# A change to a kernel

A Trainium2 kernel in raw Bass. Each change is traced through the code before it is run; then its result is given, and at the end why.

## The inputs

From the reference program:

~~~python
D_MODEL = 1024
BATCH = 1
SEQ = 512
DEPTH = 2
CTX_LEN = 256
GRID_W = 64
HEAD_DIM = 64
GLA_HEADS = 4
GLA_DK = 32
GLA_DV = 64
GLA_RANK = 16
GLA_TAU = 16.0
GLA_CHUNK = 64
NAT_HEADS = 4
NAT_WIN_ROWS = 8
NAT_WIN_COLS = 16
SWA_Q_HEADS = 8
SWA_KV_HEADS = 2
SWA_WINDOW = 128
SWA_BLOCK = SWA_WINDOW
ROPE_BASE = 10000.0
N_EXPERTS = 16
EXPERT_FF = 1024
CAPACITY_FACTOR = 2
NORM_EPS = 1e-6
GLA_WIDTH = GLA_HEADS * GLA_DV
NAT_WIDTH = NAT_HEADS * HEAD_DIM
SWA_WIDTH = SWA_Q_HEADS * HEAD_DIM
MIX_WIDTH = GLA_WIDTH + NAT_WIDTH + SWA_WIDTH
KV_WIDTHS = (GLA_HEADS * GLA_DK, GLA_WIDTH, GLA_RANK, GLA_RANK, NAT_WIDTH, NAT_WIDTH, SWA_KV_HEADS * HEAD_DIM, SWA_KV_HEADS * HEAD_DIM)
Q_WIDTHS = (GLA_HEADS * GLA_DK, GLA_WIDTH, NAT_WIDTH, SWA_WIDTH)
KV_WIDTH = sum(KV_WIDTHS)
IN_WIDTH = KV_WIDTH + sum(Q_WIDTHS)
kernel_name = 'hybrid_dit_gla_natten_swa_ecmoe'
_drawn_inputs = setup_inputs
def setup_inputs(seed: int = 0) -> dict:
    key = jax.random.key(seed)
    ks = jax.random.split(key, 18)
    def nrm(k, shape, scale):
        return jax.random.normal(k, shape, jnp.float32) * scale
    return {
        'x': nrm(ks[0], (BATCH, SEQ, D_MODEL), 1.0),
        'c': nrm(ks[1], (BATCH, D_MODEL), 1.0),
        'ctx': nrm(ks[2], (BATCH, CTX_LEN, D_MODEL), 1.0),
        'c_ctx': nrm(ks[3], (D_MODEL,), 1.0),
        'w_mod': nrm(ks[4], (DEPTH, D_MODEL, 6 * D_MODEL), 0.5 * D_MODEL ** -0.5),
        'b_mod': nrm(ks[5], (DEPTH, 6 * D_MODEL), 0.02),
        'norm_gains': 1.0 + nrm(ks[6], (DEPTH, 4, D_MODEL), 0.05),
        'w_in': nrm(ks[7], (DEPTH, D_MODEL, IN_WIDTH), D_MODEL ** -0.5),
        'w_out': nrm(ks[8], (DEPTH, MIX_WIDTH, D_MODEL), MIX_WIDTH ** -0.5),
        'gla_a_up': nrm(ks[9], (DEPTH, 2, GLA_RANK, GLA_HEADS * GLA_DK), GLA_RANK ** -0.5),
        'gla_a_bias': 1.0 + nrm(ks[10], (DEPTH, 2, GLA_HEADS * GLA_DK), 0.5),
        'gla_norm': 1.0 + nrm(ks[11], (DEPTH, GLA_DV), 0.05),
        'nat_rpb': nrm(ks[12], (DEPTH, NAT_HEADS, 2 * NAT_WIN_ROWS - 1, 2 * NAT_WIN_COLS - 1), 0.02),
        'swa_sink': nrm(ks[13], (DEPTH, SWA_Q_HEADS), 0.5),
        'w_router': nrm(ks[14], (DEPTH, D_MODEL, N_EXPERTS), D_MODEL ** -0.5),
        'w_gate': nrm(ks[15], (DEPTH, N_EXPERTS, D_MODEL, EXPERT_FF), D_MODEL ** -0.5),
        'w_up': nrm(ks[16], (DEPTH, N_EXPERTS, D_MODEL, EXPERT_FF), D_MODEL ** -0.5),
        'w_down': nrm(ks[17], (DEPTH, N_EXPERTS, EXPERT_FF, D_MODEL), EXPERT_FF ** -0.5),
    }
def setup_inputs(seed=0):
    import zlib
    import numpy as np
    out = dict(_drawn_inputs(seed))
    spreads = {}
    factors = {'nat_rpb': 8.0, 'swa_sink': 8.0}
    for name, (base, spread) in spreads.items():
        noise = np.random.default_rng([zlib.crc32(name.encode()), seed]).standard_normal(out[name].shape)
        drawn = base * np.exp(spread * noise) if base else spread * noise
        out[name] = __import__('jax').numpy.asarray(drawn.astype(out[name].dtype))
    for name, factor in factors.items():
        out[name] = (out[name] * factor).astype(out[name].dtype)
    return out
~~~

## The kernel

This version passes the check below. Parts that the changes do not touch are left out, as marked.

~~~python
import concourse.bass as bass
from concourse import mybir
from contextlib import ExitStack
P = 128
D = 1024
KC = D // P
LAT, CTX = 512, 256
TOK = LAT + CTX
NLT, NCT = LAT // P, CTX // P
NT = NLT + NCT
DEPTH = 2
GRID_W = 64
NAT_H, SWA_H, GLA_H = 4, 8, 4
# ... lines 14 to 17 left out
NAT_PARTS = [[(0, 0, 128), (192, 128, 64)], [(0, 64, 256)], [(0, 192, 256)], [(0, 320, 128), (192, 448, 64)]]
HD = 64
# ... lines 20 to 26 left out
SCALE = HD ** -0.5
# ... lines 28 to 33 left out
MOD_EARLY = 4
CTX_PAIRS = NCT * (NAT_H + SWA_H) // 2
ATT_ENDS = [CTX_PAIRS // 2, CTX_PAIRS]
MOD_GLA = [[4, 5], [22, 23]]
MOD_ATT = list(range(6, 18))
MOD_ROUTE = list(range(18, 22))
MOD_GROUPS = [(0, 4), (4, 6), (6, 12), (12, 18), (18, 22), (22, 24)]
IN_AT = [MOD_EARLY, 0]
OUT_AT = [IN_AT[0] + IN_UNITS + len(MOD_GLA[0]) + len(MOD_ATT), 0]
FFN_AT = [OUT_AT[0] + OUT_UNITS + len(MOD_ROUTE), 0]
IN_AT[1] = FFN_AT[0] + FFN_UNITS
OUT_AT[1] = IN_AT[1] + IN_UNITS + len(MOD_GLA[1])
FFN_AT[1] = OUT_AT[1] + OUT_UNITS
N_UNITS = FFN_AT[1] + FFN_UNITS
FFN_TURN = [FFN_AT[0] % RING, (FFN_AT[1] - FFN_UNITS) % RING]
def mod_at(n):
    if n < MOD_EARLY:
        return n
    for l in range(DEPTH):
        if n in MOD_GLA[l]:
            return IN_AT[l] + IN_UNITS + MOD_GLA[l].index(n)
    if n in MOD_ATT:
        return IN_AT[0] + IN_UNITS + len(MOD_GLA[0]) + MOD_ATT.index(n)
    return OUT_AT[0] + OUT_UNITS + MOD_ROUTE.index(n)
SHIFT = 2 * max(n1 - n0 - 1 for n0, n1 in MOD_GROUPS)
def mod_place(n):
    return n + 1
def mod_group(n):
    return next(g for g, (n0, n1) in enumerate(MOD_GROUPS) if n0 <= n < n1)
def lap(n):
    n -= FFN_UNITS if n >= FFN_AT[0] else 0
    return n % RING, n // RING
GK, GQ, NQ, NK, SK, SQ, AL = 0, 1, 2, 4, 6, 7, 11
NFM = 12
TM_GV, TM_NV, TM_SV, TM_GG = 0, 256, 512, 640
TMW = TM_GG + 256
C_ID, C_MF, C_MB, C_COS, C_SIN, C_ROT, C_HM, C_SUM = 0, 128, 256, 384, 896, 1408, 1536, 1540
CONSTS = C_SUM + NE
P_BMOD, P_GAIN, P_AUP, P_AB, P_GG, P_SINK = 0, 48, 80, 336, 338, 402
PARAMS = P_SINK + SWA_H
UPT = NAT_H + SWA_H
PER = {"z": 2, "z_out": 2, "softplus": 2, "scan": 12, "totc": 2, "ke_arg": 2, "ke_exp": 2, "ke": 2,
       "tot_exp": 1, "keT": 3, "keT_out": 1, "dSm": 10, "dS": 5, "state": 10, "rope": 5, "rot": 5,
       "q_arg": 6, "q_exp": 6, "qk": 6, "gla_ms": 1, "gla_rms": 1, "gate_silu": 1, "gate_gain": 2,
# ... lines 78 to 84 stand in the diff
          "h_t": (2 * KC, 6, 3, 5),
          "h_ctx": (2 * KC, 6, 3, 5),
          "gcol": (2, 2, 1, 1),
          "grow": (2, 2, 1, 1),
          "grow_out": (1, 1, 1, 1),
          "psq": (NT, NT, NLT, NLT),
          "rms": (NT, NT, 0, NLT),
          "y_used": (NT, NLT, NLT, NLT),
          "sq": (NT, NT, NT, NLT),
          "xn": (NT, NT, NT, NLT)}
ACT_K, DVE_K = (1, 2, 3, 4), (0, 5, 6, 7)
def before(name, l, half):
    return sum(PASSES[name][:2 * l + (half == "f")])
def bass_hybrid_dit(nc, x_all, cvec, consts, band_d, iotarow_d, params_d, nat_bias, wstream, xkeep, xn_lat, xn_ctx, acc_lat, acc_ctx, out):
    f32 = mybir.dt.float32
    u32 = mybir.dt.uint32
    ALU = mybir.AluOpType
    ACT = mybir.ActivationFunctionType
    AX = mybir.AxisListType.X
    V, S, T = nc.vector, nc.scalar, nc.tensor
    ctx = ExitStack()
    with ctx:
        def sb(name, n, dt=f32):
            return ctx.enter_context(nc.sbuf_tensor(name, [P, n], dt))
        ring = sb("ring", RING * UNIT)
        hT = sb("hT", KC * TOK)
        big = sb("big", NFM * TOK + NT * TMW)
        cst = sb("cst", CONSTS)
        prm = sb("prm", DEPTH * PARAMS)
        ones = sb("ones", P)
        modc = sb("modc", DEPTH * 96)
        cols = sb("cols", 2 * 2 * 2 * KC)
        gcol = sb("gcol", 2 * KC)
        router = sb("router", KC * 32)[:, :].rearrange("p (a b) -> p a b", a=KC)
        small = sb("small", 2 * 8 + 2 * 8 + 8 + 24 + 24)
        glao = sb("glao", NT * 256)
        work = sb("work", 10752)
        ps = ctx.enter_context(nc.psum_tensor("ps", [P, 8 * 512], f32))
        def bank(b, n=512, at=0):
            return ps[:, b * 512 + at:b * 512 + at + n]
        def v3(ap, a):
            return ap.rearrange("p (a b) -> p a b", a=a)
        ident = cst[:, C_ID:C_ID + P]
        X = v3(big[:, 0:NT * D], NT)
        GROW = v3(big[:, NT * D:NT * D + 2 * D], 2)
        XN = v3(big[:, 8 * D:8 * D + NT * D], NT)
        FM = v3(big[:, 0:NFM * TOK], NFM)
        TM = v3(big[:, NFM * TOK:], NT)
        NV_LAST = FM[:, AL, 0:2 * P]
        hTv = v3(hT[:, :], KC)
        ACC = v3(hT[:, :], NT)
        ringv = v3(ring[:, :], RING)
        slot = [ringv[:, j, :] for j in range(RING)] + [big[:, j * UNIT:(j + 1) * UNIT] for j in range(2)] + [big[:, 10 * D:14 * D]]
        colv = cols[:, :].rearrange("p (s w m k) -> p s w m k", s=2, w=2, m=2)
        modv = modc[:, :].rearrange("p (l n w) -> p l n w", l=DEPTH, w=2)
        ss = small[:, 0:12]
        rs = small[:, 16:16 + 12]
        gss = small[:, 40:64]
        grs = small[:, 64:88]
        def w(at, n):
            return work[:, at:at + n]
        CUM = [w(0, TOK), w(TOK, TOK)]
        E = [w((2 + i) * TOK, TOK) for i in range(6)]
        STATE = [v3(w(8 * TOK + d * NT * 256, NT * 256), NT) for d in range(2)]
        GX = 8 * TOK + 2 * NT * 256
        KET = v3(w(GX, 12 * P), 12)
        ROT = glao[:, 0:512]
        A_SB = [w(GX, 512), w(GX + 1024, 512)]
        A_TMP = w(GX + 512, 512)
        KW = 5 * P
        PR = [w(KW * i, KW) for i in range(4)]
        PTP = [v3(w(4 * KW + 2 * KW * i, 2 * KW), 2) for i in range(2)]
        BIAS = [w(8 * KW + 384 * i, 384) for i in range(4)]
        RBC = [w(8 * KW + 1536 + P * i, P) for i in range(2)]
# ... lines 159 to 165 stand in the diff
        CTMP = w(16, 16)
        silu_c = sb("silu_c", KC * 32 + SHIFT)
        CS32 = v3(silu_c[:, SHIFT:SHIFT + KC * 32], KC)
        nsink = sb("nsink", DEPTH * SWA_H)[:, :]
        masks = sb("masks", 4 * P, mybir.dt.bfloat16)
        band_lo, ident_lo = masks[:, 0:3 * P], masks[:, 3 * P:4 * P]
        AFM = sb("route_stats", 16)[:, :]
        at = [0]
        def take(n):
            at[0] += n
            assert at[0] <= 10752
            return w(at[0] - n, n)
        PT_L, PT_C = [take(512) for _ in range(2)], [take(256) for _ in range(2)]
        tokens_at = at[0]
        XST = take(KC * 2 * CW).rearrange("p (k e c) -> p k e c", k=KC, e=2)
        HT = v3(take(KC * CW), KC)
        HIDL, HIDC = take(512), take(512)
        SGL, SGC = glao[:, 0:512], glao[:, 512:1024]
        outputs_at = at[0]
        YL = [take(512) for _ in range(2)]
        context_at = at[0]
        YC = [take(512) for _ in range(2)]
        picked_at = at[0]
        take(2 * D)
        SQUARES, GAIN_X = w(tokens_at, D), w(tokens_at + D, D)
        GROW_F = [w(picked_at + D, D), w(picked_at, D)]
        RPART = w(outputs_at, TOK)
        COLS_L, PART, SROWS = v3(take(4 * PAIRS), 4), take(2), take(2 * NE)
        IOTAR = take(LAT)
        AFF = v3(take(2 * 80), 2)
        LOG = v3(take(NT * NE), NT)
        VALS = take(CAP_L)
        IDXW, VALW = take(P), take(P)
        IDXT, VALT, LATER, APART = take(48), take(48), take(NE), take(NE)
        AFT0, AFT1 = HIDL, HIDC
        idxu = sb("idxu", CAP_L, u32)
        rows_l, rows_c = sb("rows_l", PAIRS, u32), sb("rows_c", PAIRS, u32)
        add_l, add_c = sb("add_l", NE, u32), sb("add_c", NE, u32)
        XS, XSC = XN[:, 0, :], XN[0:64, 1, :]
        HALF = UNIT // 2
        halves = [(a[:, 0:HALF], a[:, HALF:UNIT]) for a in slot] + [(hT[:, 4 * D:6 * D], w(context_at, HALF))]
        X_CTX = v3(hT[:, 0:NCT * D], NCT)
        NORM = [big[:, NT * D + t * P:NT * D + (t + 1) * P] for t in range(NLT)] + [hT[:, (NCT * KC + c) * P:(NCT * KC + c + 1) * P] for c in range(NCT)]
        sems = {}
        def sem(name):
            if name not in sems:
                sems[name] = ctx.enter_context(nc.semaphore(name))
            return sems[name]
# ... lines 214 to 248 left out
        def units(l):
            out_ = []
            for ti, t in enumerate(tiles(l)):
                for kind, h in [("n", h) for h in range(NAT_H)] + [("s", h) for h in range(SWA_H)]:
                    out_.append((ti, t, kind, h))
# ... lines 254 to 258 left out
        def values(kind, h, key, local):
            if kind == "s":
                return TM[:, key, TM_SV + (h % 2) * HD:TM_SV + (h % 2 + 1) * HD]
            if local and key == NLT:
                return NV_LAST[:, h * HD:(h + 1) * HD]
            return TM[:, key, TM_NV + h * HD:TM_NV + (h + 1) * HD]
        def local_keys(t):
            if t >= NLT:
                return 0, 0
            a, b = max(t - 1, 0), min(t + 2, NLT)
            return a * P, (b - a) * P
        def pairs(l):
            return len(units(l)) // 2
        def kind_of(l, p):
            t, kind, h = units(l)[2 * p][1:]
            return t, kind, h, NAT_KEYS if kind == "n" and t < NLT else local_keys(t)[1]
# ... lines 275 to 284 left out
        def head_scores(p, nl):
            s0 = 1536 * (p % 2)
            if not nl:
                return ps[:, s0:s0 + 1024].rearrange("p (j c) -> p j c", j=2)[:, :, 0:CTX]
            a = s0 + 384 - nl
            return ps[:, a:a + 2 * (512 + nl)].rearrange("p (j c) -> p j c", j=2)[:, :, 0:nl + CTX]
        def key_order(l, p):
            t, kind, h, nl = kind_of(l, p)
            loc = [t, t + 1] if kind == "n" else [local_keys(t)[0] // P + j for j in range(nl // P)]
            if not nl:
                loc = []
            return [loc + [NLT, NLT + 1], ([NLT + 1, NLT] + loc) if nl else [NLT, NLT + 1]]
        T4, T5, PV, RT = bank(6), v3(bank(7, 256), 2), bank(7, P, 256), bank(7, P, 384)
        def stats(p):
            at_ = 8960 + 16 * (p % 4)
            return {n: w(at_ + 2 * i, 2) for i, n in enumerate(("max", "neg", "sum", "sink", "den", "recip"))}
# ... lines 301 to 387 left out
        def _(pool):
            pool.memset(silu_c[:, :], 0.0).then_inc(sem("pool_set"), 1)
            pool.dma_start(BAND, band_d).then_inc(sem("table_in"), 16)
            pool.wait_ge(sem("const_in"), 16)
            pool.wait_ge(sem("table_in"), 16)
            pool.tensor_copy(band_lo, BAND)
            pool.tensor_copy(ident_lo, ident).then_inc(sem("pool_set"), 1)
            pool.memset(router, 0.0)
            pool.memset(ones[:, :], 1.0).then_inc(sem("pool_set"), 1)
            zero = w(8 * TOK, D)
            pool.memset(zero, 0.0).then_inc(sem("acc_zero"), 1)
            pool.wait_ge(sem("acc_zero"), 1)
            pool.wait_ge(sem("proj"), n_items(0, 1))
            for t in range(NLT):
                pool.dma_start(acc_lat[2 * P * t:2 * P * (t + 1), :].rearrange("(p h) c -> p (h c)", h=2), zero).then_inc(sem("added"), 16)
            for t in range(NCT):
                pool.dma_start(acc_ctx[4 * P * t:4 * P * (t + 1), :].rearrange("(p h) c -> p (h c)", h=4), zero).then_inc(sem("added"), 16)
            for l in range(DEPTH):
                us = units(l)
                if l:
                    for t in range(NLT):
                        pool.wait_ge(sem("x_ready"), t + 1)
                        pool.dma_start(xkeep[t * P:(t + 1) * P, :], X[:, t, :]).then_inc(sem("x_saved"), 16)
                    pool.wait_ge(sem("x_saved"), 16 * (NT + NLT))
                pool.wait_ge(sem("gate_silu"), 1 + l * PER["gate_silu"])
                pool.wait_ge(sem("param_in"), 16)
                g0, n = l * PARAMS + P_GG, width(l) // P
                gates = TM[:, 0:n, TM_GG:TMW].rearrange("p t (h v) -> p t h v", h=GLA_H)
                pool.tensor_tensor(gates, gates, prm[:, g0:g0 + DV].unsqueeze(1).unsqueeze(1).broadcast_to([P, n, GLA_H, DV]), ALU.mult)\
                    .then_inc(sem("gate_gain"), 1)
                pool.wait_ge(sem("gate_gain"), 1 + l * PER["gate_gain"])
                def nat_bias_in(q):
                    t, kind, h, nl = kind_of(l, q)
                    for j in range(2):
                        n = h + j
                        pool.dma_start(BIAS[n % 4][:, 0:nl], nat_bias[l, t, n, :, 0:nl]).then_inc(sem(f"bias{n % 4}"), 16)
                nat = [q for q in range(pairs(l)) if kind_of(l, q)[1] == "n" and is_lat(l, q)]
                nt = width(l) // P
                pool.wait_ge(sem("o"), nt + l * PER["o"])
                nat_bias_in(nat[0])
                nat_bias_in(nat[1])
                pool.wait_ge(sem("gla_recip"), 1 + l)
                heads = v3(glao[:, 0:nt * 256], 4 * nt)
                pool.tensor_tensor(heads, heads, grs[:, 0:4 * nt].unsqueeze(2).broadcast_to([P, 4 * nt, DV]), ALU.mult).then_inc(sem("gate_gain"), 1)
                pool.wait_ge(sem("gate_gain"), 2 + l * PER["gate_gain"])
                outs = v3(glao[:, 0:nt * 256], nt)
# ... lines 434 to 442 stand in the diff
                pool.wait_ge(sem("pv"), pairs(l) + l * PER["pv"])
                for t in tiles(l):
                    src = x_all if l == 0 else xkeep
                    pool.dma_start(X[:, t, :], src[t * P:(t + 1) * P, :]).then_inc(sem(f"x_rows{t}"), 16)
                for i, t in enumerate(tiles(l)):
                    pool.wait_ge(sem("x_mid"), i + 1 + l * PER["x_mid"])
                    pool.wait_ge(sem("xn"), i + 1 + before("xn", l, "f"))
                    pool.dma_start(xkeep[t * P:(t + 1) * P, :], X[:, t, :]).then_inc(sem("x_saved"), 16)
                    xn_to = xn_lat[t * P:(t + 1) * P, :] if t < NLT else xn_ctx[(t - NLT) * P:(t - NLT + 1) * P, :]
                    pool.dma_start(xn_to, XN[:, t, :]).then_inc(sem("xn_saved"), 16)
                pool.wait_ge(sem("logits"), 1 + l * PER["logits"])
                if l == DEPTH - 1:
                    for t in tiles(l):
                        pool.memset(ACC[:, t, :], 0.0).then_inc(sem("acc_zero"), 1)
                pool.dma_start(IOTAR, iotarow_d).then_inc(sem("table_in"), 16)
                ctx_too = l < DEPTH - 1
                def fetch(i):
                    pool.indirect_dma_start(XS, None, xn_lat, bass.IndirectOffsetOnAxis(ap=rows_l[:, i:i + 1], axis=0)).then_inc(sem("xs_rows"), 16)
                    if ctx_too:
                        pool.indirect_dma_start(XSC, None, xn_ctx, bass.IndirectOffsetOnAxis(ap=rows_c[0:64, i:i + 1], axis=0))\
                            .then_inc(sem("xs_rows"), 16)
                pool.wait_ge(sem("xn_saved"), 16 * (len(tiles(l)) + l * NT))
                pool.wait_ge(sem("rows"), 1 + l)
                fetch(0)
                def fetch_next(i):
                    pool.wait_ge(sem("gather"), i * (3 if ctx_too else 2) + l * PER["gather"])
                    fetch(i)
                def scatter_add(n):
                    pool.wait_ge(sem("yev"), n + 1)
                    pool.wait_ge(sem("added"), ZERO_DMAS + 32 * n)
                    pool.indirect_dma_start(acc_lat, bass.IndirectOffsetOnAxis(ap=add_l[:, n:n + 1], axis=0), YL[n % 2], None,
                                            compute_op=ALU.add).then_inc(sem("added"), 16)
                    pool.indirect_dma_start(acc_ctx, bass.IndirectOffsetOnAxis(ap=add_c[:, n:n + 1], axis=0), YC[n % 2][:, 0:D // 4], None,
                                            compute_op=ALU.add).then_inc(sem("added"), 16)
                def x_again():
                    if ctx_too:
                        pool.wait_ge(ffn_used[4], NE)
                    else:
                        s, g = laps(l, FFN_UNITS - 1)
                        pool.wait_ge(*unit_used(l, NE - 1, 2))
                        pool.wait_ge(ffn_full[s], 32 * (g + 1))
                    for t in range(NLT):
                        pool.dma_start(X[:, t, :], xkeep[t * P:(t + 1) * P, :]).then_inc(sem(f"x_rows{t}"), 16)
                if ctx_too:
# ... lines 487 to 514 left out
        def _(act):
# ... lines 516 to 544 left out
            def project_out(l, unit, parts):
                n = n_items(l, unit)
                for dst, b, k, shape in parts:
                    act.wait_ge(sem("proj"), n + 1 + l * PER["proj"])
                    S.activation(dst, shape(bank(n % 4, k)), ACT.Copy).then_inc(sem("proj_out"), 1)
# ... lines 550 to 552 left out
            def fm_parts(l, unit):
                parts = []
                for j, b, t0, n in fm_items(l, unit):
                    if NQ <= b < SK and t0 == 0:
                        parts.append((by_column(FM[:, b, 0:LAT], True), b, n, lambda ap: by_column(ap, False)))
                    else:
                        parts.append((FM[:, b, t0:t0 + n], b, n, lambda ap: ap))
                return parts
# ... lines 561 to 591 left out
            def attend(l):
                def exponential(q, j):
                    t, kind, h, nl = kind_of(l, q)
                    st = stats(q)
                    act.wait_ge(sem("max"), q + 1 + l * PER["max"])
                    if q >= 2:
# ... lines 598 to 600 left out
                        if is_mid(l, q - 2):
                            act.wait_ge(sem("pv"), q - 2 + l * PER["pv"])
                    S.activation(PR[2 * (q % 2) + j][:, 0:nl + CTX], head_scores(q, nl)[:, j, :], ACT.Exp, bias=st["neg"][:, j:j + 1], scale=SCALE,
                                 accum_out=st["sum"][:, j:j + 1]).then_inc(sem("exp"), 1)
                def second_turned(q):
                    act.wait_ge(sem("turn1"), lat_upto(l, q))
                    if q >= 2:
                        act.wait_ge(sem("pv"), q - 1 + l * PER["pv"])
                    S.activation(PTP[q % 2][:, 1, 0:512], T4, ACT.Copy).then_inc(sem("pt1"), 1)
                for p in range(pairs(l) + 2):
# ... lines 611 to 614 left out
                    if in_layer(l, p - 1):
                        exponential(p - 1, 1)
                        if kind_of(l, p - 1)[1] == "s":
                            st = stats(p - 1)
                            S.activation(st["sink"], st["sink"], ACT.Exp).then_inc(sem("den"), 1)
# ... lines 620 to 852 left out
        def _(dve):
# ... lines 854 to 864 left out
            def mod_out(g, src):
# ... lines 866 to 870 left out
                V.tensor_tensor(v3(modc[:, l * 96 + a:l * 96 + a + n], n // 2), v3(src[:, 8 * n0:8 * n1], n // 2),
                                prm[:, b0:b0 + n // 2].unsqueeze(2).broadcast_to([P, n // 2, 2]), ALU.add).then_inc(sem("mod_out"), 1)
# ... lines 873 to 889 left out
            def gla_decay(l):
# ... lines 891 to 909 left out
                tot_b = gss[:, 6:12].unsqueeze(2).broadcast_to([P, NT, P])
                link(V.tensor_tensor(c3[1], tot_b, c3[1], ALU.subtract))
                link(V.tensor_tensor(CUM[1], CUM[1], E[1], ALU.add))
                for d in range(2):
                    tot = gss[:, 6 * d:6 * d + 6].unsqueeze(2).broadcast_to([P, NT, P])
                    V.tensor_tensor(v3(E[d], NT), tot, c3[d], ALU.subtract).then_inc(sem("ke_arg"), 1)
            def gla_state(l):
# ... lines 917 to 926 left out
                def step(i):
                    dve.wait_ge(sem("dS"), i + 1 + l * PER["dS"])
                    hmb = hm.unsqueeze(2).broadcast_to([P, GLA_H, DV])
# ... lines 930 to 950 left out
            def query_args(l, d):
# ... lines 952 to 955 left out
                mid = c3[:, :, P // 2:P // 2 + 1].broadcast_to([P, nt, P])
# ... lines 957 to 973 left out
            def gla_out(l):
# ... lines 975 to 979 left out
                for i in range(len(ts)):
# ... lines 981 to 983 left out
                    for d, (m, dst) in enumerate(((C_MF, A_SB[i % 2]), (C_MB, A_TMP))):
                        last = V.tensor_tensor(v3(dst, GLA_H), by_head[:, :, d * P:(d + 1) * P],
                                               cst[:, m:m + P].unsqueeze(1).broadcast_to([P, GLA_H, P]), ALU.mult)
# ... lines 987 to 997 left out
                V.tensor_scalar(EYE8, ident, 1.0 / SCALE, None, ALU.mult)
# ... lines 999 to 1002 left out
            def attend(l):
                def sinks(ap, h):
                    return ap.rearrange("p (z g) -> p g z", z=2)[:, h // 2, :]
                def maxima(p):
                    t, kind, h, nl = kind_of(l, p)
                    st = stats(p)
                    dve.wait_ge(sem("s"), p + 1 + l * PER["s"])
                    link(V.reduce_max(st["max"], head_scores(p, nl), AX))
                    if kind == "s":
                        link(V.scalar_tensor_tensor(st["neg"], st["max"], -SCALE, sinks(nsink[:, l * SWA_H:(l + 1) * SWA_H], h), ALU.mult, ALU.min))
                        p0 = l * PARAMS + P_SINK
                        V.tensor_tensor(st["sink"], sinks(prm[:, p0:p0 + SWA_H], h), st["neg"], ALU.add).then_inc(sem("max"), 1)
                    else:
                        V.tensor_scalar(st["neg"], st["max"], -SCALE, None, ALU.mult).then_inc(sem("max"), 1)
                def first_turned(q):
                    dve.wait_ge(sem("turn0"), q + 1 + l * PER["turn0"])
                    if q >= 2:
                        dve.wait_ge(sem("pv"), q - 1 + l * PER["pv"])
# ... lines 1021 to 1024 left out
                def fifth_turned(q):
                    dve.wait_ge(sem("pv"), q + l * PER["pv"])
                    V.tensor_copy(PTP[q % 2][:, :, 512:KW], T5).then_inc(sem("pt5"), 1)
                def reciprocals(q):
                    st = stats(q)
                    dve.wait_ge(sem("exp"), 2 * q + 2 + l * PER["exp"])
                    den = st["sum"]
                    if kind_of(l, q)[1] == "s":
                        done = sum(kind_of(k, r)[1] == "s" for k in range(l + 1) for r in range(pairs(k) if k < l else q + 1))
                        dve.wait_ge(sem("den"), done)
                        link(V.tensor_tensor(st["den"], st["sum"], st["sink"], ALU.add))
                        den = st["den"]
                    V.reciprocal(st["recip"], den).then_inc(sem("recip"), 1)
                def mix(q):
                    t, kind, h, nl = kind_of(l, q)
                    dve.wait_ge(sem("pv"), q + 1 + l * PER["pv"])
                    r = RBC[q % 2]
                    link(V.tensor_copy(r, RT))
                    if kind == "n" and nl:
                        dst = by_column(hTv[:, 2 + h // 2, 0:LAT], False)[:, 16 * t:16 * (t + 1), :]
                        V.tensor_tensor(dst, by_column(PV, True), by_column(r, True), ALU.mult).then_inc(sem("mix"), 1)
                    else:
                        k = 2 + h // 2 if kind == "n" else 4 + h // 2
# ... lines 1048 to 1116 left out
            def post_middle(l):
# ... lines 1118 to 1134 left out
                def normal(i):
# ... lines 1136 to 1138 left out
                    V.tensor_scalar(NORM[t], ident, rs[:, NT + t:NT + t + 1], None, ALU.mult).then_inc(sem("xn"), 1)
# ... lines 1140 to 1183 left out
            def route(l):
# ... lines 1185 to 1190 left out
                V.tensor_tensor(LOG[:, 0:nt, :], lg, st[:, 0:nt].unsqueeze(2).broadcast_to([P, nt, NE]), ALU.subtract)\
# ... lines 1192 to 1196 left out
                if ctx_too:
                    V.tensor_tensor(AFF[:, :, 64:80], LOG[:, NLT:NT, :], st[:, 12:14].unsqueeze(2).broadcast_to([P, NCT, NE]), ALU.mult)
                for h in range(2):
                    last = V.tensor_tensor(AFF[:, :, 32 * h:32 * h + NE], LOG[:, 2 * h:2 * h + 2, :],
                                           st[:, 8 + 2 * h:10 + 2 * h].unsqueeze(2).broadcast_to([P, 2, NE]), ALU.mult)
# ... lines 1202 to 1213 left out
                for src, dst, done in ((VALS, VALW, "vals"), (idxu, IDXW, "picked")):
                    for r0, n, order in wide:
                        last = V.tensor_copy(v3(dst[r0:r0 + NE, :], n), src[r0:r0 + NE, order].unsqueeze(1).broadcast_to([NE, n, P // n]))
# ... lines 1217 to 1329 left out
            for l in range(DEPTH):
                V.tensor_scalar(nsink[:, l * SWA_H:(l + 1) * SWA_H], prm[:, l * PARAMS + P_SINK:l * PARAMS + P_SINK + SWA_H], -1.0, None, ALU.mult)
# ... lines 1332 to 1353 left out
        def _(pe):
# ... lines 1355 to 1374 left out
            def turn_x():
                pe.wait_ge(sem("xn"), NT)
                for k in range(KC):
# ... lines 1378 to 1380 left out
                    for wch in range(2):
                        t0 = NLT * wch
                        for t in range(NLT if wch == 0 else NCT):
                            last = T.transpose(bank(2 * (k % 2) + wch, P, t * P), XN[:, t0 + t, k * P:(k + 1) * P], ident)
# ... lines 1385 to 1387 left out
            def project(l, unit):
# ... lines 1389 to 1394 left out
                if unit in (1, 2):
# ... lines 1396 to 1412 left out
                    if unit == 1:
                        gla_z(l)
                        for j in range(3):
                            free(n)
                            for i in range(4 if j < 2 else 2):
                                t0, b = NAT_AT[2 * j + i // 2], i % 2
                                last = T.transpose(bank(n % 4, P, i * P), FM[:, NQ + b, t0:t0 + P], ident)
# ... lines 1420 to 1446 left out
            def gla_keys(l):
                pe.wait_ge(sem("ke"), 2 + l * PER["ke"])
                for g in range(3):
                    for j in range(4):
                        n = 4 * g + j
                        last = T.transpose(bank(4 + g, P, j * P), E[n // NT][:, (n % NT) * P:(n % NT + 1) * P], ident)
# ... lines 1453 to 1471 left out
                pe.wait_ge(sem("state"), 2 * (NT - 1) + l * PER["state"])
                for n in MOD_GLA[l]:
                    mod_rows(n, bank(4))
                pe.wait_ge(sem("qk"), 6 + l * PER["qk"])
                pe.wait_ge(sem("rope"), 5 + l * PER["rope"])
                ts = tiles(l)
                def scores(i):
                    if i:
                        pe.wait_ge(sem("masked"), i + l * PER["masked"])
                    c = slice(ts[i] * P, (ts[i] + 1) * P)
                    for d in range(2):
                        for h in range(GLA_H):
                            r = slice(DK * h, DK * h + DK)
                            last = T.matmul(bank(h, P, d * P), E[3 * d + 1][r, c], E[3 * d][r, c], start=True, stop=True)
                    last.then_inc(sem("scores"), 1)
                scores(0)
                for i, t in enumerate(ts):
                    c = slice(t * P, (t + 1) * P)
                    if i >= 2:
                        pe.wait_ge(sem("o_out"), i - 1 + l * PER["o_out"])
                    for d in range(2):
                        T.matmul(bank(6 + i % 2, 256), E[3 * d + 2][:, c], STATE[d][:, t, :], start=d == 0, stop=False)
                    if i == 0:
                        mod_cols((1, 5)[l], GLA_ROW, bank(5))
                    if i + 1 < len(ts):
                        scores(i + 1)
                    pe.wait_ge(sem("A"), i + 1 + l * PER["A"])
                    for h in range(GLA_H):
                        last = T.matmul(bank(6 + i % 2, DV, h * DV), A_SB[i % 2][:, h * P:(h + 1) * P], TM[:, t, TM_GV + h * DV:TM_GV + (h + 1) * DV],
                                        start=False, stop=h == GLA_H - 1)
                    last.then_inc(sem("o"), 1)
            def attend(l):
                pe.wait_ge(sem("pool_set"), BAND_LO)
                pe.wait_ge(sem("mod_out"), (2, 6)[l])
                def mods(p):
                    if l == 0 and p == ATT_ENDS[0] + 1:
                        mod_cols(2, MODROW, bank(2))
                    if l == 0 and p == ATT_ENDS[1]:
                        pe.wait_ge(sem("mod_out"), 3)
                        mod_cols(3, MODROW, bank(5))
                    if l == 0 and p < CTX_PAIRS:
                        mod_rows(MOD_ATT[p], bank(2 if p < ATT_ENDS[0] else 5))
                def operands(p):
                    t, kind, h, nl = kind_of(l, p)
# ... lines 1516 to 1521 stand in the diff
                    q, k = operands(p)
                    both = head_scores(p, nl)
                    place = [both[:, 0, 0:nl], both[:, 1, CTX:CTX + nl]]
                    if kind == "n":
                        pe.wait_ge(sem("gla_ms"), 1 + l * PER["gla_ms"])
                        for j in range(2):
                            pe.wait_ge(sem(f"bias{(h + j) % 4}"), 16 * (t + 1) + l * PER["bias"])
                            T.matmul(place[j], EYE8, BIAS[(h + j) % 4][:, 0:nl], start=True, stop=False)
# ... lines 1530 to 1541 stand in the diff
                    both = head_scores(p, nl)
                    if nl:
                        T.matmul(both[:, 1, P:CTX], q[1], k[1][:, LAT:LAT + P], start=True, stop=True)
                        T.matmul(both[:, 0, nl:nl + P], q[0], k[0][:, LAT:LAT + P], start=True, stop=True)
                        pe.wait_ge(sem("even_c1"), lat_upto(l, p))
                        last = T.matmul(both[:, 1, 0:P], q[1], k[1][:, LAT + P:TOK], start=True, stop=True)
                    else:
                        for j in range(2):
                            last = T.matmul(both[:, j, :], q[j], k[j][:, LAT:TOK], start=True, stop=True)
                    last.then_inc(sem("s"), 1)
                def turn_first(q):
                    lat = is_lat(l, q)
                    pe.wait_ge(sem("exp"), 2 * q + (1 if lat else 2) + l * PER["exp"])
                    if q:
                        pe.wait_ge(sem("pt0"), q + l * PER["pt0"])
                    else:
                        pe.wait_ge(sem("o_out"), width(l) // P + l * PER["o_out"])
                    if is_lat(l, q - 1):
                        pe.wait_ge(sem("pt1"), lat_upto(l, q - 1))
                    for j in range(4):
                        src = PR[2 * (q % 2)][:, j * P:(j + 1) * P] if lat else PR[2 * (q % 2) + j // 2][:, (j % 2) * P:(j % 2 + 1) * P]
                        last = T.transpose(T4[:, j * P:(j + 1) * P], src, ident)
                    last.then_inc(sem("turn0"), 1)
                def turn_second(q):
                    pe.wait_ge(sem("exp"), 2 * q + 2 + l * PER["exp"])
                    pe.wait_ge(sem("pt0"), q + 1 + l * PER["pt0"])
                    for j in range(4):
                        last = T.transpose(T4[:, j * P:(j + 1) * P], PR[2 * (q % 2) + 1][:, j * P:(j + 1) * P], ident)
                    last.then_inc(sem("turn1"), 1)
                def bank7_free(q):
                    if q >= 3:
                        pe.wait_ge(sem("mix"), q - 2 + l * PER["mix"])
                        if is_mid(l, q - 2):
                            pe.wait_ge(sem("pt5"), mid_upto(l, q - 2))
                def turn_fifth(q):
                    pe.wait_ge(sem("exp"), 2 * q + 2 + l * PER["exp"])
                    for j in range(2):
                        T.transpose(T5[:, j, :], PR[2 * (q % 2) + j][:, 512:KW], ident)
                def products(q):
                    pe.wait_ge(sem("pt0"), q + 1 + l * PER["pt0"])
                    if is_lat(l, q):
                        pe.wait_ge(sem("pt1"), lat_upto(l, q))
                    if is_mid(l, q):
                        pe.wait_ge(sem("pt5"), mid_upto(l, q))
                    t, kind, h, nl = kind_of(l, q)
                    keys = key_order(l, q)
                    n = len(keys[0])
                    for j in range(n):
                        for i in range(2):
# ... lines 1591 to 1598 stand in the diff
                    for k in range(2):
                        for t in range(nt):
                            last = T.transpose(ps[:, k * TOK + t * P:k * TOK + (t + 1) * P], glao[:, t * 256 + k * P:t * 256 + (k + 1) * P], ident)
                    last.then_inc(sem("glaT"), 1)
                for p in range(pairs(l) + 3):
                    mods(p)
                    if in_layer(l, p - 2):
                        turn_first(p - 2)
                    if 2 <= p <= pairs(l):
                        pe.wait_ge(sem("exp"), 2 * (p - 1) + l * PER["exp"])
                    if l == 0 and p == CTX_PAIRS + 1:
                        pe.wait_ge(sem("mod_out"), 4)
                    if is_lat(l, p):
                        scores_local(p)
                    elif p == pairs(l):
                        turn_gla()
                    if p < pairs(l):
                        scores_context(p)
                    if is_lat(l, p - 2):
                        turn_second(p - 2)
                    if p == pairs(l) + 1:
                        w_out_first(l, 0, 4)
                    elif p == pairs(l) + 2:
                        w_out_first(l, 4, 8)
                    bank7_free(p - 2 + 1)
                    if is_mid(l, p - 2):
                        turn_fifth(p - 2)
                    if p >= 3:
                        products(p - 3)
            def gate_rows(l, half):
                n = 2 if l < DEPTH - 1 else 1
                if half == "a":
                    pe.wait_ge(sem("mix"), pairs(l) + l * PER["mix"])
                for wch in range(n):
                    pe.wait_ge(sem("gcol"), wch + 1 + before("gcol", l, half))
                    for k in range(KC):
                        b = (((4, 5), (6, 7)) if half == "a" else ((2, 3), (4, 6)))[wch][k // 4]
                        last = T.transpose(bank(b, P, k % 4 * P), gcol[:, 8 * wch + k:8 * wch + k + 1].broadcast_to([P, P]), ident)
                    last.then_inc(sem("grow"), 1)
            def w_out_pass(l, i, j, kc):
                t = tiles(l)[i]
                u = v3(ringv[:, lap(OUT_AT[l] + j)[0], :], KC)
                return T.matmul(bank(2 * (i % 2) + j), hTv[:, kc, t * P:(t + 1) * P], u[:, kc, :], start=kc == 0, stop=kc == KC - 1)
            def w_out_first(l, a, b):
# ... lines 1643 to 1652 left out
            def w_out(l):
                ctx_too = l < DEPTH - 1
                for i in range(1, len(tiles(l))):
# ... lines 1656 to 1661 left out
                    if i == 2 and ctx_too:
                        pe.wait_ge(sem("grow_out"), 1 + before("grow_out", l, "a"))
                        pe.wait_ge(sem("xn"), NCT + before("xn", l, "f"))
                        for k in range(KC):
                            for t in range(NCT):
                                last = T.transpose(bank(4 + k // 2, P, (NCT * (k % 2) + t) * P), XN[:, NLT + t, k * P:(k + 1) * P], ident)
                            if k % 2:
                                last.then_inc(sem("xT"), 1)
            def turn_lat(l):
# ... lines 1671 to 1677 left out
                for k in range(KC):
# ... lines 1679 to 1681 left out
                    for t in range(3):
                        last = T.transpose(bank(4 + k % 4, P, t * P), XN[:, t, k * P:(k + 1) * P], ident)
                    last.then_inc(sem("xT"), 1)
                pe.wait_ge(sem("xn"), n + before("xn", l, "f"))
                for b in (0, 2, 1, 3):
                    for k in (2 * b, 2 * b + 1):
                        last = T.transpose(bank(b, P, k % 2 * P), XN[:, 3, k * P:(k + 1) * P], ident)
# ... lines 1689 to 1691 left out
            def keep_busy(n):
                for _ in range(n):
                    T.matmul(bank(6), ident, cst[:, C_COS:C_COS + LAT], start=True, stop=True)
            def route(l):
# ... lines 1696 to 1709 left out
                for j in range(2):
                    last = T.transpose(ps[0:m, 7 * 512 + j * P:7 * 512 + (j + 1) * P], AFF[:, j, 0:m], ident)
# ... lines 1712 to 1719 left out
                T.transpose(bank(4, m), VALW[0:m, :], ident[0:m, 0:m]).then_inc(sem("pickedT"), 1)
                pe.wait_ge(sem("picked"), 1 + l * PER["picked"])
                T.transpose(bank(5, m), IDXW[0:m, :], ident[0:m, 0:m]).then_inc(sem("pickedT"), 1)
                keep_busy((10, 5)[l])
            def ffn(l):
# ... lines 1725 to 1729 left out
                def gather(i, g):
                    for k in range(4):
                        c0 = (4 * g + k) * P
                        last = T.transpose(bank((7, 0)[g], P, k * P), XS[:, c0:c0 + P], ident)
                    last.then_inc(sem("gather"), 1)
                def gather_ctx(i):
                    for k in range(KC):
                        last = T.transpose(bank(1, 64, k * 64), XSC[:, k * P:(k + 1) * P], ident[0:64, 0:64])
# ... lines 1738 to 1756 left out
                def turn_hidden(i, e):
                    pe.wait_ge(sem("hid"), i * 2 + (e + 1 + l * NE))
                    for j in range(4):
                        last = T.transpose(bank(5, P, j * P), HIDL[:, j * P:(j + 1) * P], ident)
                    last.then_inc(sem("hidT"), 1)
                def turn_hidden_ctx(i, e):
                    pe.wait_ge(sem("hid_c"), i * 2 + (e + 1))
                    for j in range(4):
                        last = T.transpose(bank(3, P, j * P), HIDC[:, j * P:(j + 1) * P], ident)
                    last.then_inc(sem("hidT_c"), 1)
                def expert(i, e, first, last_pair):
# ... lines 1768 to 1772 left out
                    def place(j):
                        return home(l, j if ctx_too else laps(l, SLOTS * (2 * i + e) + j)[0])
                    gate_up = [place(j) for j in range(4)]
                    down = [[v3(a, 2) for a in place(4 + j)] for j in range(2)]
# ... lines 1777 to 1926 left out
            def last_middle(l):
                def whole(t):
# ... lines 1929 to 1935 left out
                    if not summed:
                        pe.wait_ge(sem(f"x_rows{t}"), ACC_READ)
                        for h in range(2):
                            T.matmul(bank(2 * (t % 2) + h), ident, XN[:, t, h * 512:(h + 1) * 512], start=True, stop=False)
# ... lines 1940 to 1990 left out
def _constants(np):
# ... lines 1992 to 1996 left out
    d, t = np.arange(P) % HD, np.arange(LAT)
    quarter = HD // 4
    freq = np.float32(10000.0) ** (-np.arange(quarter, dtype=np.float32) / np.float32(quarter))
    pos = np.where((d < HD // 2)[:, None], (t // GRID_W)[None, :], (t % GRID_W)[None, :]).astype(np.float32)
# ... lines 2001 to 2014 left out
def _layout(np, a):
# ... lines 2016 to 2018 left out
    widths = (GLA_H * DK, GLA_H * DV, 16, 16, NAT_H * HD, NAT_H * HD, 2 * HD, 2 * HD, GLA_H * DK, GLA_H * DV, NAT_H * HD, SWA_H * HD)
    at = np.concatenate([[0], np.cumsum(widths)])
    sq_order = np.concatenate([np.arange(HD) + HD * (p // 2 + 4 * (p % 2)) for p in range(SWA_H)])
# ... lines 2022 to 2027 left out
    for l in range(DEPTH):
# ... lines 2029 to 2054 left out
        params[l, :, P_SINK:P_SINK + SWA_H] = a["swa_sink"][l][None, :]
# ... lines 2056 to 2063 left out
    for j in range(NLT):
        q = slice(j * P, (j + 1) * P)
        left = np.ones(LAT, bool)
        for at_, key, m in NAT_PARTS[j]:
# ... lines 2068 to 2070 left out
    iotarow = np.broadcast_to(np.arange(LAT, dtype=f), (P, LAT))
    return {"x_all": x_all, "cvec": cvec, "consts": _constants(np), "band": _band(np), "iotarow": iotarow, "params": params,
            "nat_bias": bias, "wstream": stream}
def kernel(**inputs):
# ... lines 2075 to 2081 left out
    for name in ("x_all", "cvec", "consts", "band", "iotarow", "params", "nat_bias", "wstream"):
        v = np.ascontiguousarray(laid[name])
        arrays[f"in_{name}"] = v
        args.append(nc.dram_tensor(f"in_{name}", v.shape, mb.dt.from_np(v.dtype), kind="ExternalInput").ap())
# ... lines 2086 to 2090 left out
    args.append(nc.dram_tensor("out_x", (LAT, D), mb.dt.float32, kind="ExternalOutput").ap())
# ... lines 2092 to 2094 left out
~~~

## The check

Each version is built for the chip and then run in the instruction-level simulator with its race detector on. The run must end, and the outputs must be finite and agree with the reference within bounds. A version can fail by a data race, a semaphore race, a deadlock, NaN or inf, wrong values, a read of memory that it has not written, or a refusal by the build. The simulator fills memory that was never written with NaN and refuses most reads of bytes that still belong to an earlier tile.

## Change 1, to the kernel above

~~~diff
--- before.py
+++ after.py
@@ -78,7 +78,7 @@
        "gla_o": 1, "router_in": 1, "router_parts": 1, "router_sb": 1,
        "logits": 1, "logit_sub": 1, "logit_exp": 1, "aff": 1, "affT": 1, "picked": 1, "vals": 1, "pickedT": 2, "ptok": 1, "comb": 1 + NLT, "acc": NCT + 1,
        "proj": 2 * NT + 29, "proj_out": 2 * NT + 29, "scores": NT, "masked": NT, "A": NT, "o": NT, "o_out": NT,
-       "s": UPT * NT // 2, "max": UPT * NT // 2, "exp": UPT * NT, "den": SWA_H * NT // 2, "recip": UPT * NT // 2, "rwide": UPT * NT // 2,
+       "s": UPT * NT // 2, "max": UPT * NT // 2, "exp": UPT * NT, "den": SWA_H * NT // 2, "recip": UPT * NT // 2,
        "turn0": UPT * NT // 2, "pt0": UPT * NT // 2, "pv": UPT * NT // 2, "mix": UPT * NT // 2, "bias": 16 * NAT_H * NLT // 4, "wo": NT, "x_mid": NT,
        "acc_zero": 1, "gather": 3 * PAIRS}
 PASSES = {"xT": (2 * KC, 8 + KC, 4, 4 + KC),
@@ -159,7 +159,6 @@
         AST = w(8960, 96)
         MODROW = w(9056, 512)
         GLA_ROW = hT[:, 0:512]
-        RWIDE = [w(9568 + P * i, P) for i in range(2)]
         EYE8 = w(9824, P)
         BAND = w(4096, 3 * P)
         CS = w(0, 16)
@@ -434,9 +433,6 @@
                 pool.tensor_tensor(outs, outs, TM[:, 0:nt, TM_GG:TMW], ALU.mult).then_inc(sem("gla_o"), 1)
                 for q in range(pairs(l)):
                     pool.wait_ge(sem("recip"), q + 1 + l * PER["recip"])
-                    if q >= 2:
-                        pool.wait_ge(sem("pv"), q - 1 + l * PER["pv"])
-                    pool.tensor_copy(v3(RWIDE[q % 2], 2), stats(q)["recip"].unsqueeze(2).broadcast_to([P, 2, HD])).then_inc(sem("rwide"), 1)
                     if q in nat and nat.index(q) + 2 < len(nat):
                         pool.wait_ge(sem("s"), q + 1 + l * PER["s"])
                         nat_bias_in(nat[nat.index(q) + 2])
@@ -1516,6 +1512,11 @@
                     qb, kb = (NQ + h // 2, NK + h // 2) if kind == "n" else (SQ + h // 2, SK)
                     head = [slice(HD * j, HD * j + HD) for j in range(2)]
                     return [FM[head[j], qb, t * P:(t + 1) * P] for j in range(2)], [FM[head[j], kb, :] for j in range(2)]
+                def beside(ap, t):
+                    own = t * P - local_keys(t)[0]
+                    if ap.shape[-1] == 3 * P:
+                        return v3(ap, 3)[:, 0:3:2, :]
+                    return ap[:, P - own:2 * P - own]
                 def scores_local(p):
                     t, kind, h, nl = kind_of(l, p)
                     k0 = local_keys(t)[0]
@@ -1530,12 +1531,18 @@
                     else:
                         off = P if t == 0 else 0
                         for j in range(2):
-                            T.matmul(place[j], ident_lo, band_lo[:, off:off + nl], start=True, stop=False)
-                    parts = NAT_PARTS[t] if kind == "n" else [(0, k0, nl)]
+                            T.matmul(beside(place[j], t), ident_lo, beside(band_lo[:, off:off + nl], t), start=True, stop=False)
+                    parts = NAT_PARTS[t] if kind == "n" else []
                     T.matmul(both[:, 0, nl + P:nl + CTX], q[0], k[0][:, LAT + P:TOK], start=True, stop=True).then_inc(sem("even_c1"), 1)
                     for at_, key, m in parts:
                         for j in (1, 0):
                             T.matmul(place[j][:, at_:at_ + m], q[j], k[j][:, key:key + m], start=False, stop=key == parts[-1][1])
+                    if kind == "s":
+                        own = t * P - k0
+                        for j in (1, 0):
+                            T.matmul(beside(place[j], t), q[j], beside(k[j][:, k0:k0 + nl], t), start=False, stop=True)
+                        for j in (1, 0):
+                            T.matmul(place[j][:, own:own + P], q[j], k[j][:, t * P:t * P + P], start=True, stop=True)
                 def scores_context(p):
                     nl = kind_of(l, p)[3]
                     q, k = operands(p)
@@ -1591,8 +1598,10 @@
                             local = nl > 0 and (j < n - 2 if i == 0 else j >= 2)
                             T.matmul(PV[HD * i:HD * i + HD, :], values(kind, h + i, keys[i][j], local), PTP[q % 2][:, i, j * P:(j + 1) * P],
                                      start=j == 0, stop=j == n - 1)
-                    pe.wait_ge(sem("rwide"), q + 1 + l * PER["rwide"])
-                    T.transpose(RT, RWIDE[q % 2], ident).then_inc(sem("pv"), 1)
+                    pe.wait_ge(sem("recip"), q + 1 + l * PER["recip"])
+                    for i in range(2):
+                        last = T.matmul(RT[HD * i:HD * i + HD, :], stats(q)["recip"][:, i:i + 1].broadcast_to([P, HD]), ident, start=True, stop=True)
+                    last.then_inc(sem("pv"), 1)
                 def turn_gla():
                     nt = width(l) // P
                     pe.wait_ge(sem("gla_o"), 1 + l * PER["gla_o"])
~~~

### Trace

1. The diff, hunk by hunk.
- `PER`: the entry `"rwide"` goes.
- Buffers: `RWIDE`, two [128,128] pieces of `work` at 9568, goes.
- Pool loop over pairs: the wait on `pv`, the broadcast copy into `RWIDE` and the increment of `rwide` go. The wait on `recip` and the bias prefetch stay.
- PE: a new helper `beside(ap, t)` picks the non-own 128-column blocks.
- `scores_local`: for kind "s" the band matmul covers only those blocks, `parts` becomes empty, and a beside matmul and an own-block matmul with `start=True` are added per head.
- `products`: the wait moves from `rwide` to `recip`. The transpose into `RT` becomes two matmuls of 64 output partitions, the last incrementing `pv`.

2. Where do the scores lie? `a = s0 + 384 - nl`, head stride `512 + nl`, `s0 = 1536 * (p % 2)`.
- `place[0]` is s0+384-nl to s0+384, inside the set's first bank.
- `place[1]` starts at a+512+nl+256 = s0+1152 and ends at s0+1152+nl, at most s0+1536, inside the third bank.
- The even head's second context block is s0+512..640 and the odd head's first is s0+896..1024, both in the second bank.
- The other context blocks are s0+384..512 (first bank) and s0+1024..1152 (third bank).

3. `beside` by hand.
- t=0: keys 0..256, `own` 0, width 256, slice `ap[:, 128:256]`, the right block. The band slice starts at `off = P`, holding own then right, so the same slice gives right.
- t=1 (t=2 alike): keys 0..384, `own` 128, width 384, blocks 0 and 2 through `v3(ap, 3)[:, 0:3:2, :]`. `off` is 0.
- t=3: k0=256, width 256, `own` 128, slice `ap[:, 0:128]`, the left block. The band slice 0..256 holds left and own, so left is taken.

Output, band and key operands go through one helper at equal widths, so the columns match. For t=1 the output is [128,2,128], 256 columns inside one bank, and the moving side is [64,2,128]. Partitions come from dim 0 only. The union with `place[j][:, own:own + P]` covers all nl columns once: 128+128 or 256+128.

4. Does the own block's `start=True` destroy a sum? The Trainium skill's PSUM page says that a `first_mm` matmul clears the written-bits of its whole 2 KiB bank in the quadrants it writes, while data stays. Order on PE for head 0's bank: band (start), beside (start=False, finding bits set by the band over exactly its columns), own (start), then context s0+384..512 (start). Nothing accumulates in that bank after own. Head 1's bank has the same sequence. `even_c1` goes to the second bank, so it clears neither. Had own come before beside, the band would have been overwritten; both beside matmuls come first in the `for j in (1, 0)` loops. This holds.

5. Does the own block lose a mask? The band no longer reaches it. The lines of `_band` are left out. From the inputs, `SWA_WINDOW = 128` and `SWA_BLOCK = SWA_WINDOW`, and the local keys are the tile and its two neighbours. Inside a tile the distance is at most 127, so a window of 128 each way masks nothing there. A narrower reading cannot be excluded from printed lines, but three blocks with block equal to window fit the wide one.

6. Could two row tiles meet in one bank? Head 0 uses rows 0..63, head 1 rows 64..127. Beside and own for j=1 write the third bank, for j=0 the first. In the second bank `even_c1` (head 0) and the odd head's last context matmul (head 1) are separated by the retained wait `pe.wait_ge(sem("even_c1"), lat_upto(l, p))`. No new pairing of heads in one bank arises.

7. With `parts` empty for "s", `parts[-1][1]` sits inside the loop body and is never evaluated. `k0` is defined at the top and used for own and beside. Kind "n" keeps its full list, so NAT scores are untouched.

8. The new `RT`. out[m,n] = sum over k of recip[k,i] * ident[k,n] = recip[n,i] for m in 64i..64i+63. The old transpose of `RWIDE` gave recip[n, m//64]. These are equal. A stride-0 stationary operand: the TensorE page writes a transpose as `in.T @ identity`, and `gate_rows` already gives it a broadcast column. The 64-partition outputs at 0 and 64 are column tiles like those of `PV[HD * i:HD * i + HD, :]`; the PSUM page allows different column tiles in one bank. Both are fp32. No recip column should be inf, since each denominator sums exponentials under a maximum shift.

9. Bits in bank 7: T5 at 0..256, PV at 256..384, RT at 384..512. The RT starts clear bits after PV's last matmul (`stop=j == n - 1`), and T5's transposes do not accumulate. Is `pv` on the second matmul enough for the first? The TensorE page has matmuls completing in program order, so yes.

10. Is recip written before PE reads it? `V.reciprocal(st["recip"], den).then_inc(sem("recip"), 1)` and PE waits `q + 1 + l * PER["recip"]`: q=0 waits 1; q=47 in layer 0 waits for an absolute 48-style total over pairs. It is the count the pool already used, so the base is consistent.

11. Can slot q%4 be overwritten under PE? `stats(q+4)` shares bytes with q. DVE's `maxima(q+4)` waits for `s` of pair q+4, and its reciprocal follows. PE issues `scores_context(q+4)` at iteration p=q+4, while `products(q)` is issued at p=q+3. Completion in program order puts the `s` increment after the reads. Example: products(0) at p=3, scores(4) at p=4. Ordered. Across layers, all `pv` are met by `mix` and by the pool's wait on `pairs(l)`.

12. RT reuse: `bank7_free(p - 1)` before `products(p - 3)` waits `mix` at p-3, so pairs 0..p-4 have been copied out by `link(V.tensor_copy(r, RT))`. At p=4, products(1) waits for mix 1. RT of pair 0 is free.

13. Removed pool waits. Does the earlier bias prefetch overrun? The pool still waits `s` at q+1 before loading pair q's buffers for the NAT pair two later, so PE's reads through `EYE8` are done. After the loop it still waits for all `pv`, so the X loads stay guarded. `rwide` has no remaining printed user. Deadlock: PE formerly needed recip through the pool; it now needs only recip, a strictly shorter chain.

14. No fault follows from the printed lines. The riskiest access is the own block's `start=True` in a bank holding freshly accumulated beside columns; the beside loop with `start=False, stop=True` placed ahead of it closes that. Remaining doubt lies with the unseen `_band` own block and the builder's acceptance of the stepped and broadcast operands. The forecast is that the version passes.

Verdict before the run: it passes the check (chance of passing: 88 in 100).

### Result

The version passed the check.

## Why change 1 passed

A near version was refused by the build:

~~~text
AssertionError: matmul: the stationary operand (lhsT) lowers to [[10752, 128], [1, 2], [0, 64]], which must be a [K, M] pattern with exactly one free dimension (got 3 dims including the partition dim); slice or rearrange lhsT so its free dims merge (the compiler back end: "RHS AP can only have one free dimension")
  line 1349, in bass_hybrid_dit: @block.tensor
  line 1991, in _: attend(l)
  line 1634, in attend: products(p - 3)
  line 1602, in products: T.transpose(RT, stats(q)["recip"].unsqueeze(2).broadcast_to([P, 2, HD]), ident).then_inc(sem("pv"), 1)
~~~

From that version to this one:

~~~diff
--- before.py
+++ after.py
@@ -1600,5 +1600,7 @@
                                      start=j == 0, stop=j == n - 1)
                     pe.wait_ge(sem("recip"), q + 1 + l * PER["recip"])
-                    T.transpose(RT, stats(q)["recip"].unsqueeze(2).broadcast_to([P, 2, HD]), ident).then_inc(sem("pv"), 1)
+                    for i in range(2):
+                        last = T.matmul(RT[HD * i:HD * i + HD, :], stats(q)["recip"][:, i:i + 1].broadcast_to([P, HD]), ident, start=True, stop=True)
+                    last.then_inc(sem("pv"), 1)
                 def turn_gla():
                     nt = width(l) // P
~~~

The easiest place to break was the operand that replaces `RWIDE`. The removed Pool copy wrote each reciprocal out 64 times, so the old transpose read a plain [128,128] tile.

The near version fed `stats(q)["recip"].unsqueeze(2).broadcast_to([P, 2, HD])` straight to `T.transpose`. It lowered to `[[10752, 128], [1, 2], [0, 64]]`: steps 1 and 0 cannot merge, so two free dims remain. The build refused it. The rule is the message's: the stationary operand must be "a [K, M] pattern with exactly one free dimension".

The passing lines differ only there. `stats(q)["recip"][:, i:i + 1].broadcast_to([P, HD])` leaves one step-0 free dim of 64, and one matmul per head fills `RT[HD * i:HD * i + HD, :]`. With `ident` moving, row m of half i holds `recip[n, i]` in column n, the value the old transpose gave. `last.then_inc(sem("pv"), 1)` covers both, since the Trainium skill's TensorE page says matmuls complete in program order. The wait on `recip` replaces the one on `rwide`.

That nothing else in the change breaks rests on the pass and on order in the code, such as both `beside` matmuls preceding the own block's `start=True`. Chip behaviour: not run.

The trace in hindsight. The forecast was right. Step 8 decided it: it found the value of `RT` equal and the broadcast column legal by comparison with `gate_rows`. It did not state the one-free-dimension rule, and step 14 ranked the own block's `start=True` as the riskiest access, whereas the near version broke on the stationary operand.

Step 10 is false: "q=47 in layer 0 waits for an absolute 48-style total". `UPT * NT // 2` is 12 * 6 / 2 = 36, so the last q is 35 and it waits for 36.

Step 5 inferred the window from the inputs, because the lines of `_band` are left out. The pass settles for this check that dropping the own block's mask keeps the values within bounds. It also settles step 14's doubt: the builder accepts these stepped and broadcast operands.

To carry over. When a matmul or transpose is made to read a broadcast view in place of a materialised tile, lower the stationary operand by hand and check that its free dims merge into exactly one.
